# A change to a kernel

A Trainium2 kernel in raw Bass. Each change is traced through the code before it is run; then its result is given, and at the end why.

## The inputs

From the reference program:

~~~python
D_MODEL = 1024
BATCH = 1
SEQ = 256
DEPTH = 1
DEC_BATCH = 8
DEC_SEQ = 8
PAST_LEN = 2048
PAGE_SIZE = 128
N_META = 16
HA_HEADS = 4
HA_DK = 128
HA_DV = 128
HA_QK = HA_HEADS * HA_DK
HA_WIDTH = HA_HEADS * HA_DV
HA_IN = 2 * HA_QK + 2 * HA_WIDTH
HA_CHUNK = 64
HB_HEADS = 8
HB_HEAD = 64
HB_WIDTH = HB_HEADS * HB_HEAD
LORA_W = 64
LORA_A = 64
LORA_G = 128
RWKV_IN = 3 * HB_WIDTH + LORA_W + LORA_A + LORA_G
D_IN = HA_IN + RWKV_IN
MIX_WIDTH = HA_WIDTH + HB_WIDTH
PEER_HEADS = 8
N_KEYS = 128
N_EXPERTS = N_KEYS * N_KEYS
D_KEY = 256
PEER_TOPK = 16
PEER_BLOCK = 256
EPS = 1e-6
GN_EPS = 64e-5
kernel_name = 'hymba_hgrn2_rwkv7_peer_step'
_drawn_inputs = setup_inputs
def setup_inputs(seed: int = 0) -> dict:
    key = jax.random.key(seed)
    ks = iter(jax.random.split(key, 40))
    nrm = lambda shape, scale: scale * jax.random.normal(next(ks), shape, jnp.float32)
    return {
        'x_prompt': nrm((BATCH, SEQ, D_MODEL), 1.0),
        'x_sample': nrm((DEC_BATCH, DEC_SEQ, D_MODEL), 1.0),
        'state_hgrn': nrm((DEPTH, DEC_BATCH, HA_HEADS, HA_DK, HA_DV), 0.5),
        'state_rwkv': nrm((DEPTH, DEC_BATCH, HB_HEADS, HB_HEAD, HB_HEAD), 0.3),
        'state_shift': nrm((DEPTH, DEC_BATCH, RWKV_IN), 1.0),
        'meta_tokens': nrm((N_META, D_MODEL), 1.0),
        'norm1': 1.0 + nrm((DEPTH, D_MODEL), 0.02),
        'w_in': nrm((DEPTH, D_MODEL, D_IN), D_MODEL ** -0.5),
        'lb_theta': nrm((DEPTH + 1, HA_QK), 0.3),
        'hgrn_norm': 1.0 + nrm((DEPTH, HA_WIDTH), 0.02),
        'mu_shift': jax.random.uniform(next(ks), (DEPTH, RWKV_IN), jnp.float32),
        'w0': jax.random.uniform(next(ks), (DEPTH, HB_WIDTH), jnp.float32, -5.0, 0.5),
        'w_w2': nrm((DEPTH, LORA_W, HB_WIDTH), 0.05),
        'a0': nrm((DEPTH, HB_WIDTH), 0.1),
        'a_w2': nrm((DEPTH, LORA_A, HB_WIDTH), 0.05),
        'g_w2': nrm((DEPTH, LORA_G, HB_WIDTH), LORA_G ** -0.5),
        'k_k': 0.85 + nrm((DEPTH, HB_WIDTH), 0.05),
        'k_a': 1.0 + nrm((DEPTH, HB_WIDTH), 0.05),
        'r_k': nrm((DEPTH, HB_WIDTH), 0.1),
        'ln_w': 1.0 + nrm((DEPTH, HB_WIDTH), 0.02),
        'ln_b': nrm((DEPTH, HB_WIDTH), 0.01),
        'w_out': nrm((DEPTH, MIX_WIDTH, D_MODEL), 0.5 * MIX_WIDTH ** -0.5),
        'norm2': 1.0 + nrm((DEPTH, D_MODEL), 0.02),
        'peer_wq': nrm((DEPTH, D_MODEL, PEER_HEADS * D_KEY), D_MODEL ** -0.5),
        'peer_keys': nrm((DEPTH, 2, N_KEYS, D_KEY // 2), (D_KEY // 2) ** -0.5),
        'peer_u': nrm((DEPTH, N_EXPERTS, D_MODEL), D_MODEL ** -0.5),
        'peer_v': nrm((DEPTH, N_EXPERTS, D_MODEL), 0.5),
        'norm_f': 1.0 + nrm((D_MODEL,), 0.02),
    }
def setup_inputs(seed=0):
    import zlib
    import numpy as np
    out = dict(_drawn_inputs(seed))
    spreads = {}
    factors = {'hgrn_norm': 3.094, 'ln_w': 3.539, 'ln_b': 15.288, 'norm_f': 9.692}
    for name, (base, spread) in spreads.items():
        noise = np.random.default_rng([zlib.crc32(name.encode()), seed]).standard_normal(out[name].shape)
        drawn = base * np.exp(spread * noise) if base else spread * noise
        out[name] = jnp.asarray(drawn.astype(out[name].dtype))
    for name, factor in factors.items():
        out[name] = (out[name] * factor).astype(out[name].dtype)
    return out
~~~

## The kernel

This version passes the check below. Parts that the changes do not touch are left out, as marked.

~~~python
from contextlib import ExitStack
import numpy as np
import concourse.bass as bass
from concourse import mybir
ALU = mybir.AluOpType
ACT = mybir.ActivationFunctionType
AX = mybir.AxisListType.X
F32 = mybir.dt.float32
F32R = mybir.dt.float32r
U32 = mybir.dt.uint32
P = 128
D = 1024
KD = D // P
META, SEQ, NS, LS = 16, 256, 8, 8
# ... lines 15 to 21 left out
NT = SEQ + NS * LS
PT = [(0, 128), (128, 128), (256, 64)]
PH, NK, TOPK = 8, 128, 16
NBLK = NK
NMASK = 12
(M_ID, M_BU, M_BL, M_EU, M_SU, M_IU, M_TBU, M_TBL, M_TIU, M_HI, M_HO, M_B64) = range(NMASK)
def shape_constants():
# ... lines 29 to 45 left out
    col = np.arange(C)
# ... lines 47 to 58 left out
def build_program(nc, inp, out):
    with ExitStack() as whole:
        names = [0]
        def sem(name):
            names[0] += 1
            return whole.enter_context(nc.semaphore(f"{name}_{names[0]}"))
        def linker(eng, s):
            n = [0]
            def link(ins):
                n[0] += 1
                ins.then_inc(s, 1)
                eng.wait_ge(s, n[0])
            return link
        class Mem:
            def __init__(self):
                self.ctx = ExitStack()
            def sb(self, name, shape, dt=F32):
                names[0] += 1
                return self.ctx.enter_context(nc.sbuf_tensor(f"{name}_{names[0]}", shape, dt))
            def ps(self, name, shape):
                names[0] += 1
                return self.ctx.enter_context(nc.psum_tensor(f"{name}_{names[0]}", shape, F32))
            def free(self):
                self.ctx.close()
        base = Mem()
        ident = base.sb("identity", [P, P])
        iota = base.sb("iota", [P, P])
        feat = base.sb("feat", [P, NFEAT])
        epsc = base.sb("epsc", [P, 4])
        xh = base.sb("xh", [P, KD, NT], F32R)
        xl = base.sb("xl", [P, KD, NT], F32R)
        mask_mem = Mem()
        masks = mask_mem.sb("masks", [P, NMASK, P])
        misc = mask_mem.sb("misc", [P, NMISC])
        restart = misc[:, 0:C]
        seq9 = misc[:, C:C + 9]
        pat16 = misc[:, C + 9 + P:C + 9 + P + 144]
# ... lines 96 to 102 stand in the diff
        mixT = mix_mem.sb("mixT", [P, 8, C])
        zb_mem = Mem()
        zbT = zb_mem.sb("zbT", [P, FB, 289 + 9 * NS])
        za_mem = Mem()
        qT = za_mem.sb("qT", [P, HA, C])
        fT = za_mem.sb("fT", [P, HA, C])
        kT = za_mem.sb("kT", [P, HA, C])
        zoT = za_mem.sb("zoT", [P, HA, C])
        vtok = za_mem.sb("vtok", [P, 3, HA, P])
        in_mem = Mem()
        xnT = in_mem.sb("xnT", [P, KD, C])
        wslot = in_mem.sb("wslot", [P, 4, KD, P])
        wzi = in_mem.sb("wzi", [P, KD, 512])
# ... lines 116 to 118 left out
        t1 = Mem()
# ... lines 120 to 122 left out
        pst = t1.ps("pst", [P, 2, 4, P])
        x_in, c_in = sem("x_in"), sem("c_in")
        sq_done, rt_done, rstd_done, xn_done, dv1 = (sem(n) for n in ("sq", "rt", "rstd", "xn", "dv1"))
        tr_full, tr_free = sem("tr_full"), sem("tr_free")
        const_ready = sem("const_ready")
        with nc.Block() as block:
            @block.sync
            def _(sp):
                sp.dma_start(x[:], inp["x_rows"].rearrange("k p d -> p k d")).then_inc(x_in, 16)
                sp.dma_start(masks[:], inp["masks"]).then_inc(c_in, 16)
                sp.dma_start(misc[:], inp["misc"]).then_inc(c_in, 16)
                sp.dma_start(feat[:], inp["feat"]).then_inc(c_in, 16)
                sp.dma_start(ident[:], inp["masks"][:, M_ID]).then_inc(c_in, 16)
                sp.dma_start(iota[:], inp["misc"][:, C + 9:C + 9 + P]).then_inc(c_in, 16)
            @block.gpsimd
            def _(pool):
                pool.memset(epsc[:, 0:1], EPS).then_inc(const_ready, 1)
                pool.memset(epsc[:, 1:2], GN_EPS).then_inc(const_ready, 1)
                pool.memset(epsc[:, 2:3], 0.0).then_inc(const_ready, 1)
                pool.memset(zbT[:, :, 0:1], 0.0).then_inc(const_ready, 1)
# ... lines 143 to 192 left out
        with nc.Block() as block:
            @block.sync
            def _(sp):
                sp.dma_start(wzi[:], inp["w_zi"]).then_inc(zi_in, 16)
                sp.dma_start(shift0[:], inp["shift0"]).then_inc(sh_in, 16)
                for n in range(NF):
                    if n >= 4:
                        sp.wait_ge(z_full, 3 + n - 3)
                    sp.dma_start(wslot[:, n % 4], inp["w_tiles"][n]).then_inc(w_in_slot[n % 4], 16)
            @block.tensor
            def _(pe):
# ... lines 204 to 209 left out
                for n in range(NF):
                    bank = (n + 3) % 8
# ... lines 212 to 225 left out
            def _(act):
                act.wait_ge(a2, 1)
                act.activation(lbt[:, 2:4], lbt[:, 0:2], ACT.Exp).then_inc(a2, 1)
                for n, (kind, i) in enumerate(tiles):
                    bank = (n + 3) % 8
# ... lines 231 to 244 left out
            def _(dve):
# ... lines 246 to 264 left out
                for n, (kind, i) in enumerate(tiles[:12]):
                    bank = (n + 3) % 8
# ... lines 267 to 304 left out
            def _(pool):
                pool.memset(prod16[:], 0.0).then_inc(prod_zero, 1)
                pool.memset(prod8[:], 0.0).then_inc(prod_zero, 1)
                pool.memset(suf16[:], 1.0).then_inc(prod_zero, 1)
                pool.memset(suf8[:], 1.0).then_inc(prod_zero, 1)
# ... lines 310 to 393 left out
            def _(act):
                for i in range(3):
                    act.wait_ge(kt_full, i + 1)
                    act.activation(ktok[0:TW[i], i], psK[0:TW[i]], ACT.Copy).then_inc(kt_free, 1)
# ... lines 398 to 415 left out
            def _(sp):
                sp.dma_start(sth[:], inp["state_h"]).then_inc(hs_in, 16)
                sp.wait_ge(st_ready, NCH)
                sp.dma_start(out["hgrn_p"], sts[:, NCH - 1]).then_inc(hst_out, 16)
                sp.wait_ge(st_ready, NCH + 2 * HA)
                sp.dma_start(out["hgrn_s"], stn[:]).then_inc(hst_out, 16)
                sp.wait_ge(hst_out, 32)
# ... lines 423 to 462 left out
            def _(pool):
                for h in range(HA):
                    if h >= 2:
                        pool.wait_ge(kv_full, NCH + 2 * (h - 1))
                    pool.tensor_tensor(vexp[0:96, h % 2], vtok[0:96, 2, h:h + 1, :].to_broadcast([96, NS, P]),
                                       seq9[0:96, 0:NS].unsqueeze(2).to_broadcast([96, NS, P]), ALU.mult) \
                        .then_inc(vexp_ready, 1)
# ... lines 470 to 504 left out
            def _(act):
                for h in range(HA):
                    act.wait_ge(o_full, h + 1)
                    act.activation(osq[:, h], po[:, h, 0:C], ACT.Square).then_inc(sq_ready, 1)
                for h in range(HA):
                    act.wait_ge(ms_full, h + 1)
                    act.activation(rsh[:, 0, h], kv[:, h, 0:C], ACT.Sqrt, bias=epsc[:, 0:1], scale=1.0 / P).then_inc(rt_h, 1)
# ... lines 512 to 548 left out
        with nc.Block() as block:
            @block.sync
            def _(sp):
                sp.dma_start(lora[:], inp["lora"].rearrange("p (a f) -> p a f", a=2)).then_inc(lora_in, 16)
                sp.wait_ge(sh_done, 2)
                sp.dma_start(out["shift"], sh_out[:]).then_inc(shout, 16)
                sp.wait_ge(shout, 16)
# ... lines 556 to 566 left out
            def _(pe):
# ... lines 568 to 587 left out
                for n in range(9):
# ... lines 589 to 597 left out
                    src = zm[:, 8:12] if what == 0 else (Bh, Kh)[what - 1]
# ... lines 599 to 602 left out
            def _(act):
# ... lines 604 to 625 left out
                for n in range(9):
                    what, i = divmod(n, 3)
                    act.wait_ge(tok_full, n + 1)
                    src = psl[:, 4 + n % 2, :]
# ... lines 630 to 701 left out
        TT = m6.sb("TT", [P, 3, HB, P])
# ... lines 703 to 729 left out
        for i, q, name, _, _, _, who in ops:
# ... lines 731 to 734 left out
        with nc.Block() as block:
            @block.tensor
            def _(pe):
                for i in range(3):
                    w, cs = TW[i], slice(P * i, P * i + TW[i])
                    first = order6.index((i, 0, "N2"))
                    for n in range(NSC):
# ... lines 742 to 747 left out
                        bank = pb6[:, n % 8]
# ... lines 749 to 758 left out
                    for n, (_, q, name, lhs, rhs, dst, who) in enumerate(o for o in ops if o[0] == i):
# ... lines 760 to 767 left out
                        for m in range(4):
                            h = 4 * q + m
                            pick = lambda a: TT[0:w, i, h, 0:w] if a == "TT" else ident[0:w, 0:w] if a == "ident" \
# ... lines 771 to 777 left out
            def _(dve):
                dn = 0
                for i in range(3):
                    w = TW[i]
                    first = order6.index((i, 0, "N2"))
# ... lines 783 to 786 left out
                    for n in range(NSC):
                        dve.wait_ge(sc_full, NSC * i + n + 1)
                        bank = pb6[0:w, n % 8, :, 0:w]
# ... lines 790 to 814 left out
            def _(act):
                for i in range(3):
                    w = TW[i]
                    first = order6.index((i, 0, "N2"))
# ... lines 819 to 849 left out
        with nc.Block() as block:
# ... lines 851 to 956 left out
            def _(dve):
                pend = lambda c: pinc[:, :, c:c + 1].to_broadcast([P, 4, HN])
                for c in range(4):
# ... lines 960 to 968 left out
                    src = psSt[:, 0:256].rearrange("p (j v) -> p j v", j=4)
# ... lines 970 to 1027 left out
        with nc.Block() as block:
            @block.tensor
            def _(pe):
                for j in range(4):
                    pe.matmul(pmu[:, j, 0:C], masks[:, M_B64], yT[:, j], start=True, stop=True).then_inc(mu_full, 1)
                for j in range(4):
                    pe.wait_ge(ysq_ready, j + 1)
                    pe.matmul(pvar[:, j, 0:C], masks[:, M_B64], ysq[:, j], start=True, stop=True).then_inc(var_full, 1)
# ... lines 1036 to 1044 left out
            def _(dve):
                link = linker(dve, dv8)
                for j in range(4):
                    dve.wait_ge(mu_full, j + 1)
                    dve.scalar_tensor_tensor(out=yc[:, j], in0=pmu[:, j, 0:C], scalar=-1.0 / HN, in1=yT[:, j],
                                             op0=ALU.mult, op1=ALU.add).then_inc(c_ready, 1)
                dve.wait_ge(c_ready, 4)
                for j in range(4):
                    dve.wait_ge(sd_ready, j + 1)
                    link(dve.reciprocal(sd[:, j], sd[:, j]))
                    link(dve.tensor_tensor(yc[:, j], yc[:, j], sd[:, j], ALU.mult))
                    link(dve.tensor_scalar(yc[:, j], yc[:, j], col("ln_w", j), col("ln_b", j), ALU.mult, ALU.add))
                    link(dve.tensor_tensor(yc[:, j], yc[:, j], bonusT[:, j], ALU.add))
                    link(dve.tensor_tensor(mixT[:, 4 + j], yc[:, j], gT[:, j], ALU.mult))
        ps8.free()
        m7.free()
# ... lines 1061 to 1070 stand in the diff
        rs9 = m9.sb("rs9", [P, 16])
# ... lines 1072 to 1080 stand in the diff
            def _(sp):
                sp.dma_start(wo[:], inp["w_out"]).then_inc(wo_in, 16)
                sp.dma_start(x1[:], inp["x_rows"].rearrange("k p d -> p k d")).then_inc(x1_in, 16)
                for i in range(3):
                    sp.wait_ge(x1_ready, i + 1)
                    for a, b, c0 in KEEP[i]:
                        sp.dma_start(x1_dram[c0:c0 + b - a], x1[a:b, i]).then_inc(x1_saved, 16)
                sp.wait_ge(x1_saved, 64)
            @block.tensor
            def _(pe):
                pe.wait_ge(wo_in, 16)
                for i in range(3):
# ... lines 1093 to 1096 left out
                    ins.then_inc(mix_full, 1)
                for n in range(3 * KD):
                    i, j = divmod(n, KD)
                    if j == 0:
                        pe.wait_ge(rn9, i + 1)
                    if n % 4 == 0 and n >= 8:
                        pe.wait_ge(tr9_free, n // 4 - 1)
                    w = TW[i]
                    ins = pe.transpose(ptr[:, n // 4 % 2, n % 4, 0:w], x1[0:w, i, P * j:P * j + P], ident[0:w, 0:w])
# ... lines 1106 to 1108 left out
            def _(act):
                for i in range(3):
                    act.wait_ge(x1_ready, i + 1)
                    if i:
                        act.wait_ge(sq9d, i)
                    w = TW[i]
                    act.activation(sq9[0:w], x1[0:w, i], ACT.Square, accum_out=rs9[0:w, i:i + 1]).then_inc(sq9d, 1)
                    act.wait_ge(sq9d, i + 1)
                    act.activation(rs9[0:w, 3 + i:4 + i], rs9[0:w, i:i + 1], ACT.Sqrt, bias=epsc[0:w, 0:1],
                                   scale=1.0 / D).then_inc(rt9, 1)
            @block.vector
            def _(dve):
                dve.wait_ge(x1_in, 16)
                for i in range(3):
                    dve.wait_ge(mix_full, i + 1)
                    w = TW[i]
                    dve.tensor_tensor(x1[0:w, i], x1[0:w, i], pmix[0:w, 2 * i:2 * i + 2].rearrange("p a b -> p (a b)"),
                                      ALU.add).then_inc(x1_ready, 1)
                dve.wait_ge(x1_saved, 64)
                for i in range(3):
                    w = TW[i]
                    dve.wait_ge(rt9, i + 1)
                    dve.reciprocal(rs9[0:w, 6 + i:7 + i], rs9[0:w, 3 + i:4 + i]).then_inc(rc9, 1)
                dve.wait_ge(rc9, 3)
                for i in range(3):
                    w = TW[i]
                    dve.tensor_scalar(x1[0:w, i], x1[0:w, i], rs9[0:w, 6 + i:7 + i], None, ALU.mult).then_inc(rn9, 1)
                for n in range(3 * KD):
                    i, j = divmod(n, KD)
# ... lines 1138 to 1194 stand in the diff
                            pe.wait_ge(keys_in, 16)
                        pe.wait_ge(q_ready, m + 1)
                        if m >= 2:
                            pe.wait_ge(s_ready, m - 1)
                        for i, (c0, w) in enumerate(PT):
# ... lines 1200 to 1233 stand in the diff
                        for g in range(groups):
                            ins = dve.max(values(g)[:, e], source(g))
                        link(ins)
                        for g in range(groups):
                            ins = dve.max_index(index(g)[:, e], values(g)[:, e], source(g))
                        link(ins)
                        if half == 0:
                            for g in range(groups):
# ... lines 1242 to 1407 stand in the diff
        lo = [ring.sb(f"lo{u}", [P, 4, P], F32R) for u in range(4)]
        ch = [xh[:, s] for s in range(2)]
        cl = [xl[:, s] for s in range(2)]
        ps13 = Mem()
        acc = ps13.ps("acc", [P, KD, 512])
        v_in = [sem(f"v_in{u}") for u in range(4)]
        v_hi, v_lo, v_mm, c_hi, c_lo = (sem(n) for n in ("v_hi", "v_lo", "v_mm", "c_hi", "c_lo"))
        with nc.Block() as block:
            @block.sync
            def _(sp):
                def step(i, first):
                    for u in range(4):
                        if not first:
                            sp.wait_ge(v_lo, 4 * i + (u - 3))
                        src = inp["v"][bass.ds(2 * i + u // 2, 1), :, 512 * (u % 2):512 * (u % 2) + 512]
                        sp.dma_start(raw[u][:], src.rearrange("b p n -> p (b n)")).then_inc(v_in[u], 16)
                step(0, True)
                with sp.Fori(1, STEPS) as i:
                    step(i, False)
            @block.scalar
            def _(act):
                def step(i, first):
                    for u in range(4):
                        act.wait_ge(v_in[u], 16 * i + 16)
                        if not first:
# ... lines 1433 to 1441 left out
            def _(dve):
                def step(i):
# ... lines 1444 to 1453 left out
            def _(pe):
                def step(i, first, last):
                    for u in range(4):
# ... lines 1457 to 1459 left out
                        begin, end = first and u < 2, last and u >= 2
# ... lines 1461 to 1503 left out
            def _(pe):
                pe.wait_ge(o_taken, KD)
                for i, (c0, w) in enumerate(PT):
                    for j in range(KD):
                        ins = pe.transpose(acc[0:w, 2 * i + j // 4, P * (j % 4):P * (j % 4) + P], oT[:, j, c0:c0 + w], ident[:])
                    ins.then_inc(y_full14, 1)
# ... lines 1510 to 1570 left out
def kernel(**inputs):
# ... lines 1572 to 1575 left out
    inp = {k: nc.dram_tensor(f"in_{k}", v.shape, mybir.dt.from_np(v.dtype), kind="ExternalInput").ap()
# ... lines 1577 to 1592 left out
~~~

## The check

Each version is built for the chip and then run in the instruction-level simulator with its race detector on. The run must end, and the outputs must be finite and agree with the reference within bounds. A version can fail by a data race, a semaphore race, a deadlock, NaN or inf, wrong values, a read of memory that it has not written, or a refusal by the build. The simulator fills memory that was never written with NaN and refuses most reads of bytes that still belong to an earlier tile.

## Change 1, to the kernel above

~~~diff
--- before.py
+++ after.py
@@ -96,7 +96,6 @@
         pat8 = misc[:, C + 9 + P + 144:C + 9 + P + 288]
         ones = misc[:, C + 9 + P + 288:C + 9 + P + 288 + P]
         x1_dram = nc.dram_tensor("x1_scratch", [NT, D], F32).ap()
-        rt_dram = nc.dram_tensor("rt_scratch", [P, 3, NT], F32).ap()
         def col(name, i=0, n=1):
             return feat[:, FEAT[name] + i:FEAT[name] + i + n]
         mix_mem = Mem()
@@ -1061,10 +1060,7 @@
         m6.free()
         y_mem.free()
         zb_mem.free()
-        rt_mem = Mem()
-        RT = rt_mem.sb("RT", [P, 3, NT])
         m9 = Mem()
-        x2T = m9.sb("x2T", [P, KD, NT])
         wo = m9.sb("wo", [P, 8, D])
         x1 = m9.sb("x1", [P, 3, D])
         sq9 = m9.sb("sq9", [P, D])
@@ -1072,9 +1068,9 @@
         ps9 = Mem()
         pmix = ps9.ps("pmix", [P, 6, 512])
         ptr = ps9.ps("ptr", [P, 2, 4, P])
-        x1_in, wo_in, mix_full, x1_ready, sq9d, rt9, rc9, rn9, tr9_full, tr9_free, x1_saved = (
+        x1_in, wo_in, mix_full, x1_ready, sq9d, rt9, rc9, rn9, tr9_full, tr9_free, x1_saved, xh_done = (
             sem(n) for n in ("x1_in", "wo_in", "mix_full", "x1_ready", "sq9d", "rt9", "rc9", "rn9", "tr9_full", "tr9_free",
-                             "x1_saved"))
+                             "x1_saved", "xh_done"))
         KEEP = [[(META, P, 0)], [(0, P, P - META)], [(0, 16, 240), (32, 96, 256)]]
         with nc.Block() as block:
             @block.sync
@@ -1138,57 +1134,197 @@
                     if n % 4 == 0:
                         dve.wait_ge(tr9_full, n // 4 + 1)
                     for a, b, c0 in KEEP[i]:
-                        ins = dve.tensor_scalar(x2T[:, j, c0:c0 + b - a], ptr[:, n // 4 % 2, n % 4, a:b],
+                        ins = dve.tensor_scalar(xh[:, j, c0:c0 + b - a], ptr[:, n // 4 % 2, n % 4, a:b],
                                                 col("norm2", j), None, ALU.mult)
                     if n % 4 == 3:
+                        ins.then_inc(xh_done, 1)
+                        dve.wait_ge(xh_done, n // 4 + 1)
+                        for m in range(n - 3, n + 1):
+                            for a, b, c0 in KEEP[i]:
+                                ins = dve.scalar_tensor_tensor(out=xl[:, m % KD, c0:c0 + b - a],
+                                                               in0=ptr[:, m // 4 % 2, m % 4, a:b], scalar=col("norm2", m % KD),
+                                                               in1=xh[:, m % KD, c0:c0 + b - a], op0=ALU.mult,
+                                                               op1=ALU.subtract)
                         ins.then_inc(tr9_free, 1)
         ps9.free()
-        m10 = Mem()
-        sc = m10.sb("sc", [P, 3, 16, NK])
-        wqs = m10.sb("wqs", [P, 3, KD, P])
-        qpT = m10.sb("qpT", [P, 2, NT])
-        keysT = m10.sb("keysT", [P, 2, NK])
-        top = m10.sb("top", [P, 16, TOPK])
-        topi = m10.sb("topi", [P, 16, TOPK], U32)
-        topf = m10.sb("topf", [P, 16, TOPK])
-        cand = m10.sb("cand", [P, PH, TOPK, TOPK])
-        best = m10.sb("best", [P, PH, TOPK])
-        flat = m10.sb("flat", [P, PH, TOPK], U32)
-        rank = m10.sb("rank", [P, 2, PH, TOPK], U32)
-        rankf = m10.sb("rankf", [P, 2, PH, TOPK])
-        pick = m10.sb("pick", [P, PH, TOPK, TOPK])
-        picked = m10.sb("picked", [P, 3, 3, P])
-        gsum = m10.sb("gsum", [P, 2, PH])
+        m9.free()
+        mix_mem.free()
+        mask_mem.free()
+        NQ, NA = 16, 48
+        NG = NBLK - NA
+        assert 4 * NG == NT and NA % 2 == 0
+        big_mem = Mem()
+        hid = big_mem.sb("hid", [P, NBLK, NT])
+        hflat = hid[:].rearrange("p b t -> p (b t)")
+        ring = Mem()
+        raw = [ring.sb(f"raw{r}", [P, 2, 256]) for r in range(4)]
+        hi = [ring.sb(f"hi{u}", [P, 2, P], F32R) for u in range(4)]
+        lo = [ring.sb(f"lo{u}", [P, 2, P], F32R) for u in range(4)]
+        wide = lambda a: a[:].rearrange("p k n -> p (k n)")
+        RT = ring.sb("RT", [P, 3, NT])
+        act_h = [ring.sb(f"act_h{q}", [P, NT]) for q in range(2)]
+        oh1 = [ring.sb(f"oh1_{s}", [P, 2, NK]) for s in range(2)]
+        oh2 = [ring.sb(f"oh2_{s}", [P, 2, NK]) for s in range(2)]
+        at = [(NBLK * NT)]
+        def scratch(*shape):
+            n = int(np.prod(shape))
+            at[0] -= n
+            names_ = "abcd"[:len(shape)]
+            flat = hflat[:, at[0]:at[0] + n]
+            if len(shape) == 1:
+                return flat
+            return flat.rearrange(f"p ({' '.join(names_)}) -> p {' '.join(names_)}", **dict(zip(names_, shape)))
+        sc = scratch(3, NQ, NK)
+        qpT = scratch(2, NT)
+        keysT = scratch(2, NK)
+        top = scratch(16, TOPK)
+        topi = scratch(16, TOPK).bitcast(U32)
+        topf = scratch(16, TOPK)
+        cand = scratch(PH, TOPK, TOPK)
+        best = scratch(3, PH, TOPK)
+        flat = scratch(PH, TOPK).bitcast(U32)
+        rank = scratch(2, PH, TOPK).bitcast(U32)
+        rankf = scratch(2, PH, TOPK)
+        pick = scratch(2, PH, TOPK, TOPK)
+        picked = scratch(3, 3, P)
+        gsum = scratch(2, PH)
+        CLEAN = NA * NT
+        DIRTY = at[0]
+        assert DIRTY > CLEAN
         ps10 = Mem()
-        pq = ps10.ps("pq", [P, 2, 512])
+        ph = ps10.ps("ph", [P, 2, 512])
         pss = ps10.ps("pss", [P, 2, 4, P])
-        ptp = ps10.ps("ptp", [P, 3, 512])
-        wq_in = [sem(f"wq_in{i}") for i in range(3)]
-        keys_in, q_full, q_ready, s_full, s_ready, dv10, e10, pk_ready, pt_full, rt_ready, split_ready, rt_saved = (
-            sem(n) for n in ("keys_in", "q_full", "q_ready", "s_full", "s_ready", "dv10", "e10", "pk_ready", "pt_full",
-                             "rt_ready", "split_ready", "rt_saved"))
+        ptp = ps10.ps("ptp", [P, 4, P])
+        pg = ps10.ps("pg", [P, 2, 4, NK])
+        t_in = [sem(f"t_in{r}") for r in range(4)]
+        (keys_in, t_hi, lo_dve, lo_pool, t_mm, q_ready, s_full, s_ready, dv10, e_in, e_out, pk_ready, pt_full, rt_ready,
+         ones_set, ones_set_dve, h_done, g_done, h_used, oh_ready, g_mm, g_used) = (sem(n) for n in (
+             "keys_in", "t_hi", "lo_dve", "lo_pool", "t_mm", "q_ready", "s_full", "s_ready", "dv10", "e_in", "e_out",
+             "pk_ready", "pt_full", "rt_ready", "ones_set", "ones_set_dve", "h_done", "g_done", "h_used", "oh_ready", "g_mm", "g_used"))
         NEG = -3.0e38
+        QU = 4 * NQ
         with nc.Block() as block:
             @block.sync
             def _(sp):
-                sp.dma_start(keysT[:], inp["keysT"]).then_inc(keys_in, 16)
-                for n in range(16):
-                    if n >= 3:
-                        sp.wait_ge(q_full, n - 2)
-                    sp.dma_start(wqs[:, n % 3], inp["w_q"][n]).then_inc(wq_in[n % 3], 16)
-                sp.wait_ge(rt_ready, 3)
-                sp.dma_start(rt_dram, RT[:]).then_inc(rt_saved, 16)
-                sp.wait_ge(rt_saved, 16)
+                sp.dma_start(keysT, inp["keysT"]).then_inc(keys_in, 16)
+                for n in range(2 * NQ):
+                    if n >= 4:
+                        sp.wait_ge(lo_dve, 2 * (n - 3))
+                    sp.dma_start(wide(raw[n % 4]), inp["w_q"][n // 2, :, 4 * (n % 2):4 * (n % 2) + 4, :]
+                                 .rearrange("p k n -> p (k n)")).then_inc(t_in[n % 4], 16)
+                def block_half(b, r):
+                    src = inp["uT"][bass.ds(b, 1), :, 4 * (r % 2):4 * (r % 2) + 4, :]
+                    sp.dma_start(wide(raw[r]), src.rearrange("b p k n -> p (b k n)")).then_inc(t_in[r], 16)
+                for r in range(4):
+                    sp.wait_ge(lo_dve, QU - 6 + 2 * r)
+                    block_half(r // 2, r)
+                with sp.Fori(1, NA // 2) as i:
+                    for r in range(4):
+                        sp.wait_ge(lo_pool, 8 * i + (2 * r - 6))
+                        block_half(2 * i + r // 2, r)
+                for r in range(4):
+                    sp.wait_ge(lo_pool, 4 * NA - 6 + 2 * r)
+                    block_half(NA + r // 2, r)
+                with sp.Fori(1, NG // 2) as i:
+                    for r in range(4):
+                        sp.wait_ge(t_mm, QU + 4 * NA + 8 * i + (2 * r - 6))
+                        block_half(2 * i + (NA + r // 2), r)
+            @block.gpsimd
+            def _(pool):
+                pool.memset(hflat[:, CLEAN:DIRTY], 1.0).then_inc(ones_set, 1)
+                def low(u, n):
+                    pool.wait_ge(t_hi, n)
+                    pool.tensor_tensor(wide(lo[u % 4]), raw[u // 2][:, u % 2], wide(hi[u % 4]),
+                                       ALU.subtract).then_inc(lo_pool, 1)
+                with pool.Fori(0, NA // 2) as i:
+                    for u in range(8):
+                        low(u, QU + 8 * i + (u + 1))
+                pool.wait_ge(rt_ready, 3)
+                pool.memset(hflat[:, DIRTY:DIRTY + (NBLK * NT - DIRTY) // 2], 1.0).then_inc(ones_set, 1)
+                with pool.Fori(0, NG // 2) as i:
+                    for u in range(1, 8, 2):
+                        low(u, QU + 4 * NA + 8 * i + (u + 1))
+            @block.scalar
+            def _(act):
+                def high(u, landed, n, reuse=True):
+                    if u % 2 == 0:
+                        act.wait_ge(t_in[u // 2], landed)
+                    if reuse:
+                        act.wait_ge(t_mm, n - 3)
+                    act.activation(wide(hi[u % 4]), raw[u // 2][:, u % 2], ACT.Copy).then_inc(t_hi, 1)
+                for n in range(NQ + 1):
+                    if n < NQ:
+                        for u in range(4):
+                            m = 4 * n + u
+                            high(m % 8, 16 * (n // 2 + 1), m, m >= 4)
+                    if n >= 1:
+                        m = n - 1
+                        act.wait_ge(t_mm, 4 * n)
+                        if m >= 2:
+                            act.wait_ge(s_full, m - 1)
+                        act.activation(qpT[:, m % 2], ph[:, m % 2, 0:NT], ACT.Copy).then_inc(q_ready, 1)
+                    if n >= 2:
+                        m = n - 2
+                        act.wait_ge(s_full, m + 1)
+                        act.activation(sc[:, 0:2, m], pss[:, m % 2, 0:2], ACT.Copy)
+                        act.activation(sc[0:64, 2, m], pss[0:64, m % 2, 2], ACT.Copy).then_inc(s_ready, 1)
+                m = NQ - 1
+                act.wait_ge(s_full, m + 1)
+                act.activation(sc[:, 0:2, m], pss[:, m % 2, 0:2], ACT.Copy)
+                act.activation(sc[0:64, 2, m], pss[0:64, m % 2, 2], ACT.Copy).then_inc(s_ready, 1)
+                def gelu(b, q, quarters):
+                    act.wait_ge(t_mm, quarters)
+                    act.activation(hid[:, bass.ds(b, 1), :].rearrange("p b t -> p (b t)"), ph[:, q, 0:NT],
+                                   ACT.Gelu).then_inc(h_done, 1)
+                def step_a(i, first):
+                    for u in range(8):
+                        high(u, 16 * (NQ // 2 + 1) + 16 * i, QU + 8 * i + u)
+                        if u == 1 and not first:
+                            gelu(2 * i - 1, 1, QU + 8 * i)
+                        if u == 5:
+                            gelu(2 * i, 0, QU + 8 * i + 4)
+                step_a(0, True)
+                with act.Fori(1, NA // 2) as i:
+                    step_a(i, False)
+                gelu(NA - 1, 1, QU + 4 * NA)
+                act.wait_ge(e_in, 3)
+                act.activation(best, best, ACT.Exp).then_inc(e_out, 1)
+                def gelu_b(q, quarters, used):
+                    act.wait_ge(t_mm, quarters)
+                    if used is not None:
+                        act.wait_ge(h_used, used)
+                    act.activation(act_h[q][:], ph[:, q, 0:NT], ACT.Gelu).then_inc(g_done, 1)
+                def step_b(i, first, second):
+                    q0 = QU + 4 * NA
+                    for u in range(8):
+                        high(u, 16 * (NQ // 2 + 1 + NA // 2) + 16 * i, q0 + 8 * i + u)
+                        if u == 1 and not first:
+                            gelu_b(1, q0 + 8 * i, None if second else 2 * i - 2)
+                        if u == 5:
+                            gelu_b(0, q0 + 8 * i + 4, None if first else 2 * i - 1)
+                step_b(0, True, False)
+                step_b(1, False, True)
+                with act.Fori(2, NG // 2) as i:
+                    step_b(i, False, False)
+                gelu_b(1, QU + 4 * NBLK, NG - 2)
             @block.tensor
             def _(pe):
-                for n in range(17):
-                    if n < 16:
-                        pe.wait_ge(wq_in[n % 3], 16 * (n // 3 + 1))
+                def quarter(o, u, sub):
+                    s = u % 4
+                    for k in range(2):
+                        c = 2 * sub + k
+                        begin, end = c == 0, c == KD - 1
+                        pe.matmul(o, hi[s][:, k], xh[:, c], start=begin, stop=False)
+                        pe.matmul(o, hi[s][:, k], xl[:, c], start=False, stop=False)
+                        ins = pe.matmul(o, lo[s][:, k], xh[:, c], start=False, stop=end)
+                    ins.then_inc(t_mm, 1)
+                for n in range(NQ + 1):
+                    if n < NQ:
                         if n >= 2:
                             pe.wait_ge(q_ready, n - 1)
-                        for k in range(KD):
-                            ins = pe.matmul(pq[:, n % 2, 0:NT], wqs[:, n % 3, k], x2T[:, k], start=k == 0, stop=k == KD - 1)
-                        ins.then_inc(q_full, 1)
+                        for u in range(4):
+                            pe.wait_ge(lo_dve, 4 * n + u + 1)
+                            quarter(ph[:, n % 2, 0:NT], u, u)
                     if n:
                         m = n - 1
                         if m == 0:
@@ -1200,34 +1336,54 @@
                             ins = pe.matmul(pss[0:w, m % 2, i], qpT[:, m % 2, c0:c0 + w], keysT[:, m % 2], start=True,
                                             stop=True)
                         ins.then_inc(s_full, 1)
+                def step_a(i, first):
+                    for u in range(8):
+                        if u % 4 == 0 and not first:
+                            pe.wait_ge(h_done, 2 * i + (u // 4 - 1))
+                        pe.wait_ge(lo_pool, 8 * i + (u + 1))
+                        quarter(ph[:, u // 4, 0:NT], u, u % 4)
+                step_a(0, True)
+                with pe.Fori(1, NA // 2) as i:
+                    step_a(i, False)
+                pe.wait_ge(pk_ready, 3)
                 for i, (c0, w) in enumerate(PT):
-                    pe.wait_ge(pk_ready, i + 1)
+                    if i:
+                        pe.wait_ge(rt_ready, i)
                     for k in range(3):
-                        ins = pe.transpose(ptp[:, k, c0:c0 + w], picked[0:w, i, k], ident[0:w, 0:w])
+                        ins = pe.transpose(ptp[:, k, 0:w], picked[0:w, i, k], ident[0:w, 0:w])
                     ins.then_inc(pt_full, 1)
-            @block.scalar
-            def _(act):
-                for n in range(17):
-                    if n < 16:
-                        act.wait_ge(q_full, n + 1)
-                        if n >= 2:
-                            act.wait_ge(s_full, n - 1)
-                        act.activation(qpT[:, n % 2], pq[:, n % 2, 0:NT], ACT.Copy).then_inc(q_ready, 1)
-                    if n:
-                        m = n - 1
-                        act.wait_ge(s_full, m + 1)
-                        act.activation(sc[:, 0:2, m], pss[:, m % 2, 0:2], ACT.Copy)
-                        act.activation(sc[0:64, 2, m], pss[0:64, m % 2, 2], ACT.Copy).then_inc(s_ready, 1)
-                act.activation(xh[:], x2T[:], ACT.Copy).then_inc(split_ready, 1)
-                for i, (c0, w) in enumerate(PT):
-                    act.wait_ge(e10, 2 * i + 1)
-                    act.activation(best[0:w], best[0:w], ACT.Exp).then_inc(e10, 1)
+                def step_b(i, first):
+                    for q in range(2):
+                        if not first:
+                            pe.wait_ge(g_used, 2 * i + (q - 1))
+                        for s in range(2):
+                            pe.wait_ge(oh_ready, 4 * i + (2 * q + s + 1))
+                            for t in range(2):
+                                ins = pe.matmul(pg[:, q, 2 * s + t], oh2[s][:, t], oh1[s][:, t], start=True, stop=True)
+                            ins.then_inc(g_mm, 1)
+                        if first:
+                            pe.wait_ge(h_done, NA - 1 + q)
+                        else:
+                            pe.wait_ge(g_done, 2 * i + (q - 1))
+                        for u in range(4):
+                            if u % 2 == 0:
+                                pe.wait_ge(lo_dve, QU + 4 * i + (2 * q + u // 2 + 1))
+                            else:
+                                pe.wait_ge(lo_pool, 4 * NA + 4 * i + (2 * q + u // 2 + 1))
+                            quarter(ph[:, q, 0:NT], u, u)
+                step_b(0, True)
+                with pe.Fori(1, NG // 2) as i:
+                    step_b(i, False)
             @block.vector
             def _(dve):
                 link = linker(dve, dv10)
-                dve.wait_ge(s_ready, 16)
-                dve.wait_ge(split_ready, 1)
-                dve.tensor_tensor(xl[:], x2T[:], xh[:], ALU.subtract)
+                def low(u, n):
+                    dve.wait_ge(t_hi, n)
+                    dve.tensor_tensor(wide(lo[u % 4]), raw[u // 2][:, u % 2], wide(hi[u % 4]),
+                                      ALU.subtract).then_inc(lo_dve, 1)
+                for n in range(QU):
+                    low(n % 8, n + 1)
+                dve.wait_ge(s_ready, NQ)
                 def top16(values, index, source, groups):
                     for half in range(2):
                         e = slice(8 * half, 8 * half + 8)
@@ -1242,166 +1398,89 @@
                                 ins = dve.match_replace(out=source(g), in_to_replace=values(g)[:, e], in_values=source(g),
                                                         imm_value=NEG)
                             link(ins)
+                dve.memset(best, 0.0).then_inc(ones_set_dve, 1)
+                dve.wait_ge(ones_set_dve, 1)
                 for i, (c0, w) in enumerate(PT):
                     top16(lambda g: top[0:w, g], lambda g: topi[0:w, g], lambda g: sc[0:w, i, g], 16)
                     dve.tensor_copy(topf[0:w], topi[0:w])
                     pairs = top[0:w].rearrange("p (h a) k -> p h a k", a=2)
                     link(dve.tensor_tensor(cand[0:w], pairs[:, :, 0, :].unsqueeze(3).to_broadcast([w, PH, TOPK, TOPK]),
                                            pairs[:, :, 1, :].unsqueeze(2).to_broadcast([w, PH, TOPK, TOPK]), ALU.add))
-                    top16(lambda g: best[0:w, g], lambda g: flat[0:w, g],
+                    top16(lambda g: best[0:w, i, g], lambda g: flat[0:w, g],
                           lambda g: cand[0:w, g].rearrange("p a b -> p (a b)"), PH)
-                    link(dve.tensor_copy(gsum[0:w, 0], best[0:w, :, 0]))
-                    dve.tensor_tensor(best[0:w], best[0:w], gsum[0:w, 0].unsqueeze(2).to_broadcast([w, PH, TOPK]),
-                                      ALU.subtract).then_inc(e10, 1)
+                    link(dve.tensor_copy(gsum[0:w, 0], best[0:w, i, :, 0]))
+                    dve.tensor_tensor(best[0:w, i], best[0:w, i], gsum[0:w, 0].unsqueeze(2).to_broadcast([w, PH, TOPK]),
+                                      ALU.subtract).then_inc(e_in, 1)
                     dve.tensor_single_scalar(rank[0:w, 0], flat[0:w], 4, ALU.logical_shift_right)
                     link(dve.tensor_single_scalar(rank[0:w, 1], flat[0:w], TOPK - 1, ALU.bitwise_and))
                     link(dve.tensor_copy(rankf[0:w], rank[0:w]))
+                    keys = lambda a: topf[0:w].rearrange("p (h a) k -> p h a k", a=2)[:, :, a, :].unsqueeze(2)
+                    four = [w, PH, TOPK, TOPK]
                     for a in range(2):
-                        keys = topf[0:w].rearrange("p (h a) k -> p h a k", a=2)[:, :, a, :].unsqueeze(2)
-                        link(dve.tensor_tensor(pick[0:w], rankf[0:w, a].unsqueeze(3).to_broadcast([w, PH, TOPK, TOPK]),
-                                               iota[0:w, 0:TOPK].unsqueeze(1).unsqueeze(1).to_broadcast([w, PH, TOPK, TOPK]),
-                                               ALU.is_equal))
-                        link(dve.tensor_tensor(pick[0:w], pick[0:w], keys.to_broadcast([w, PH, TOPK, TOPK]), ALU.mult))
-                        link(dve.tensor_reduce(picked[0:w, i, a].rearrange("p (h k) -> p h k", h=PH), pick[0:w], AX, ALU.add))
-                    dve.wait_ge(e10, 2 * i + 2)
-                    link(dve.tensor_reduce(gsum[0:w, 0], best[0:w], AX, ALU.add))
+                        ins = dve.tensor_tensor(pick[0:w, a], rankf[0:w, a].unsqueeze(3).to_broadcast(four),
+                                                iota[0:w, 0:TOPK].unsqueeze(1).unsqueeze(1).to_broadcast(four), ALU.is_equal)
+                    link(ins)
+                    for a in range(2):
+                        ins = dve.tensor_tensor(pick[0:w, a], pick[0:w, a], keys(a).to_broadcast(four), ALU.mult)
+                    link(ins)
+                    for a in range(2):
+                        ins = dve.tensor_reduce(picked[0:w, i, a].rearrange("p (h k) -> p h k", h=PH), pick[0:w, a], AX, ALU.add)
+                    link(ins)
+                for i, (c0, w) in enumerate(PT):
+                    if i == 0:
+                        dve.wait_ge(e_out, 1)
+                    link(dve.tensor_reduce(gsum[0:w, 0], best[0:w, i], AX, ALU.add))
                     link(dve.reciprocal(gsum[0:w, 1], gsum[0:w, 0]))
-                    dve.tensor_tensor(picked[0:w, i, 2].rearrange("p (h k) -> p h k", h=PH), best[0:w],
+                    dve.tensor_tensor(picked[0:w, i, 2].rearrange("p (h k) -> p h k", h=PH), best[0:w, i],
                                       gsum[0:w, 1].unsqueeze(2).to_broadcast([w, PH, TOPK]), ALU.mult).then_inc(pk_ready, 1)
-                    dve.wait_ge(pk_ready, i + 1)
-                dve.wait_ge(pt_full, 3)
-                for k in range(3):
-                    dve.tensor_copy(RT[:, k], ptp[:, k, 0:NT]).then_inc(rt_ready, 1)
+                for i, (c0, w) in enumerate(PT):
+                    dve.wait_ge(pt_full, i + 1)
+                    dve.tensor_copy(RT[:, :, c0:c0 + w], ptp[:, 0:3, 0:w]).then_inc(rt_ready, 1)
+                dve.wait_ge(rt_ready, 3)
+                dve.memset(hflat[:, DIRTY + (NBLK * NT - DIRTY) // 2:], 1.0).then_inc(ones_set_dve, 1)
+                dve.wait_ge(ones_set_dve, 2)
+                dve.wait_ge(ones_set, 2)
+                dve.wait_ge(h_done, NA)
+                def times_gates(t0, q, group):
+                    dve.wait_ge(g_mm, group)
+                    h = hid[:, :, bass.ds(t0, 4)]
+                    dve.tensor_tensor(h, h, pg[:, q].rearrange("p t k -> p k t"), ALU.mult).then_inc(g_used, 1)
+                def times_hidden(b, q, done):
+                    dve.wait_ge(g_done, done)
+                    h = hid[:, bass.ds(b, 1), :].rearrange("p b t -> p (b t)")
+                    dve.tensor_tensor(h, h, act_h[q][:], ALU.mult).then_inc(h_used, 1)
+                def step_b(i, first):
+                    for q in range(2):
+                        none = first and q == 0
+                        for s in range(2):
+                            if not none:
+                                dve.wait_ge(g_mm, 4 * i + (2 * q + s - 1))
+                            t0 = 8 * i + (4 * q + 2 * s)
+                            for t in range(2):
+                                dve.tensor_scalar(oh1[s][:, t], iota[:], RT[:, 0, bass.ds(t0 + t, 1)],
+                                                  RT[:, 2, bass.ds(t0 + t, 1)], ALU.is_equal, ALU.mult)
+                            dve.tensor_tensor(oh2[s][:], iota[:].unsqueeze(1).to_broadcast([P, 2, NK]),
+                                              RT[:, 1, bass.ds(t0, 2)].unsqueeze(2).to_broadcast([P, 2, NK]),
+                                              ALU.is_equal).then_inc(oh_ready, 1)
+                        low(4 * q, QU + 4 * NA + 8 * i + (4 * q + 1))
+                        if not none:
+                            if not (first and q == 1):
+                                dve.wait_ge(h_used, 2 * i + (q - 1))
+                            times_gates(8 * i + (4 * q - 4), 1 - q, 4 * i + 2 * q)
+                        low(4 * q + 2, QU + 4 * NA + 8 * i + (4 * q + 3))
+                        if not none:
+                            dve.wait_ge(g_used, 2 * i + q)
+                            times_hidden(2 * i + (NA + q - 1), 1 - q, 2 * i + q)
+                step_b(0, True)
+                with dve.Fori(1, NG // 2) as i:
+                    step_b(i, False)
+                dve.wait_ge(h_used, NG - 1)
+                times_gates(NT - 4, 1, 2 * NG)
+                dve.wait_ge(g_used, NG)
+                times_hidden(NBLK - 1, 1, NG)
         ps10.free()
-        m10.free()
-        m9.free()
-        rt_mem.free()
-        mix_mem.free()
-        mask_mem.free()
-        big_mem = Mem()
-        hid = big_mem.sb("hid", [P, NBLK, NT])
-        ring = Mem()
-        raw = [ring.sb(f"raw{u}", [P, 512]) for u in range(4)]
-        hi = [ring.sb(f"hi{u}", [P, 4, P], F32R) for u in range(4)]
-        lo = [ring.sb(f"lo{u}", [P, 4, P], F32R) for u in range(4)]
-        wide = lambda a: a[:].rearrange("p k n -> p (k n)")
-        ps11 = Mem()
-        ph = ps11.ps("ph", [P, 2, 512])
-        u_in = [sem(f"u_in{u}") for u in range(4)]
-        u_hi, u_lo, u_mm, h_done = (sem(n) for n in ("u_hi", "u_lo", "u_mm", "h_done"))
+        ring.free()
         STEPS = NBLK // 2
-        with nc.Block() as block:
-            @block.sync
-            def _(sp):
-                def step(i, first):
-                    for u in range(4):
-                        if not first:
-                            sp.wait_ge(u_lo, 4 * i + (u - 3))
-                        src = inp["uT"][bass.ds(2 * i + u // 2, 1), :, 4 * (u % 2):4 * (u % 2) + 4, :]
-                        sp.dma_start(raw[u][:], src.rearrange("b p k n -> p (b k n)")).then_inc(u_in[u], 16)
-                step(0, True)
-                with sp.Fori(1, STEPS) as i:
-                    step(i, False)
-            @block.scalar
-            def _(act):
-                def gelu(b, bank, count):
-                    act.wait_ge(u_mm, count)
-                    act.activation(hid[:, bass.ds(b, 1), :].rearrange("p b t -> p (b t)"), ph[:, bank, 0:NT],
-                                   ACT.Gelu).then_inc(h_done, 1)
-                def step(i, first):
-                    for u in range(4):
-                        act.wait_ge(u_in[u], 16 * i + 16)
-                        if not first:
-                            act.wait_ge(u_mm, 4 * i + (u - 3))
-                        act.activation(wide(hi[u]), raw[u][:], ACT.Copy).then_inc(u_hi, 1)
-                        if u == 1 and not first:
-                            gelu(2 * i - 1, 1, 4 * i)
-                        if u == 3:
-                            gelu(2 * i, 0, 4 * i + 2)
-                step(0, True)
-                with act.Fori(1, STEPS) as i:
-                    step(i, False)
-                gelu(NBLK - 1, 1, 2 * NBLK)
-            @block.vector
-            def _(dve):
-                def step(i):
-                    for u in range(4):
-                        dve.wait_ge(u_hi, 4 * i + (u + 1))
-                        dve.tensor_tensor(wide(lo[u]), raw[u][:], wide(hi[u]), ALU.subtract).then_inc(u_lo, 1)
-                with dve.Fori(0, STEPS) as i:
-                    step(i)
-            @block.tensor
-            def _(pe):
-                def step(i, first):
-                    for u in range(4):
-                        if u % 2 == 0 and not first:
-                            pe.wait_ge(h_done, 2 * i + (u // 2 - 1))
-                        pe.wait_ge(u_lo, 4 * i + (u + 1))
-                        for k in range(4):
-                            o, c = ph[:, u // 2, 0:NT], 4 * (u % 2) + k
-                            begin, end = c == 0, c == KD - 1
-                            pe.matmul(o, hi[u][:, k], xh[:, c], start=begin, stop=False)
-                            pe.matmul(o, hi[u][:, k], xl[:, c], start=False, stop=False)
-                            ins = pe.matmul(o, lo[u][:, k], xh[:, c], start=False, stop=end)
-                        ins.then_inc(u_mm, 1)
-                step(0, True)
-                with pe.Fori(1, STEPS) as i:
-                    step(i, False)
-        ps11.free()
-        ring.free()
-        m12 = Mem()
-        RT = m12.sb("RT2", [P, 3, NT])
-        oh1 = [m12.sb(f"oh1_{s}", [P, 4, NK]) for s in range(2)]
-        oh2 = [m12.sb(f"oh2_{s}", [P, 4, NK]) for s in range(2)]
-        ps12 = Mem()
-        pg = ps12.ps("pg", [P, 2, 4, NK])
-        r_in, oh_ready, g_full, g_used = (sem(n) for n in ("r_in", "oh_ready", "g_full", "g_used"))
-        GROUPS = NT // 4
-        with nc.Block() as block:
-            @block.sync
-            def _(sp):
-                sp.dma_start(RT[:], rt_dram).then_inc(r_in, 16)
-            @block.vector
-            def _(dve):
-                dve.wait_ge(r_in, 16)
-                def times(t0, s, count):
-                    dve.wait_ge(g_full, count)
-                    h = hid[:, :, bass.ds(t0, 4)]
-                    dve.tensor_tensor(h, h, pg[:, s].rearrange("p t k -> p k t"), ALU.mult).then_inc(g_used, 1)
-                def step(i, first):
-                    for s in range(2):
-                        if not first:
-                            dve.wait_ge(g_full, 2 * i + (s - 1))
-                        for t in range(4):
-                            at = 8 * i + 4 * s + t
-                            dve.tensor_scalar(oh1[s][:, t], iota[:], RT[:, 0, bass.ds(at, 1)], RT[:, 2, bass.ds(at, 1)],
-                                                    ALU.is_equal, ALU.mult)
-                        keys = RT[:, 1, bass.ds(8 * i + 4 * s, 4)]
-                        dve.tensor_tensor(oh2[s][:], iota[:].unsqueeze(1).to_broadcast([P, 4, NK]),
-                                          keys.unsqueeze(2).to_broadcast([P, 4, NK]), ALU.is_equal).then_inc(oh_ready, 1)
-                        if s == 1:
-                            times(8 * i, 0, 2 * i + 1)
-                        elif not first:
-                            times(8 * i - 4, 1, 2 * i)
-                step(0, True)
-                with dve.Fori(1, GROUPS // 2) as i:
-                    step(i, False)
-                times(NT - 4, 1, GROUPS)
-            @block.tensor
-            def _(pe):
-                def step(i, first):
-                    for s in range(2):
-                        pe.wait_ge(oh_ready, 2 * i + (s + 1))
-                        if not first:
-                            pe.wait_ge(g_used, 2 * i + (s - 1))
-                        for t in range(4):
-                            ins = pe.matmul(pg[:, s, t], oh2[s][:, t], oh1[s][:, t], start=True, stop=True)
-                        ins.then_inc(g_full, 1)
-                step(0, True)
-                with pe.Fori(1, GROUPS // 2) as i:
-                    step(i, False)
-        ps12.free()
-        m12.free()
         ring = Mem()
         raw = [ring.sb(f"raw{u}", [P, 512]) for u in range(4)]
         hi = [ring.sb(f"hi{u}", [P, 4, P], F32R) for u in range(4)]
~~~

### Trace

1. Hunks in order.
- `rt_dram`, `RT` (old pool) and `x2T` go. Phase 9 writes `xh` and `xl` straight from `ptr`; new semaphore `xh_done`.
- `hid` moves earlier, and routing scratch is carved out of it. The new ring holds `raw`, `hi`, `lo`, `RT`, `act_h`, `oh1`, `oh2`. PSUM holds `ph`, `pss`, `ptp`, `pg`.
- One block now does queries (16 tiles), phase A (48 blocks) and phase B (80 blocks with gates), with sync, Pool, ACT, PE and DVE streams.
- Routing batches `best` and `pick`, and one Exp serves all three token tiles.
- The separate up-projection and gate blocks go.

2. Phase 9. At n=3, i=0, `xh[:, j, ...]` is written for j=0..3, then `dve.wait_ge(xh_done, 1)`, then m=0..3 compute `ptr*norm2 - xh` into `xl`. Is `ptr` released too early? `tr9_free` now sits on the last `xl` op. Group n-3..n never crosses an i, since 4 divides 8; the last n=23 waits `xh_done` 6, the sixth increment. KEEP columns 0..111, 112..239, 240..255 and 256..319 cover NT=320. Both buffers are fully written.

3. Space. `hid` 128*320*4 = 163840 bytes. Ring: raw 8192, hi 4096, lo 4096, RT 3840, act_h 2560, oh1 2048, oh2 2048, together 26880. Base without `feat`: 512+512+16+10240+10240 = 21520. The sum is 212240. The Trainium skill's SBUF page gives about 208 KiB usable, leaving about 600 bytes, or about 150 columns of `feat`. NFEAT's value is left out; the per-feature vectors among the inputs come to roughly 80 columns, about 320 bytes. It appears to fit, with a small margin. PSUM: 2+2+1+2 = 7 banks.

4. Scratch. Sizes: 6144+640+256+256+256+256+2048+384+128+256+256+4096+1152+16 = 16144, so DIRTY = 40960-16144 = 24816, above CLEAN = 15360. Phase A's GELU writes stay below 15360. Does a memset to 1.0 trample live scratch? The Pool second memset waits `rt_ready` 3, the DVE one likewise. `rt_ready` follows `pt_full` (PE has read `picked`), which follows Exp; `s_ready` 16 covers `qpT`, `keysT`, `sc`. The halves meet at 32888, and Pool's first memset covers 15360..24816. All 80 later blocks become ones, and DVE waits `ones_set` 2 and `ones_set_dve` 2.

5. Query ring. Half n waits `lo_dve` 2(n-3); at n=4 that is 2, both quarters of half 0. ACT quarter m=9 uses raw[0], landed 16*(2//2+1)=32, the second load of slot 0. `t_mm >= m-3` frees hi[m%4] and, through `t_hi`, lo. PE needs `lo_dve` 4n+u+1, DVE produces m+1. Tile n's bank n%2 waits `q_ready` n-1. ACT at n waits `s_full` n-1, produced in PE trip n-1, which needs `q_ready` n-1 from ACT trip n-1: no cycle. Last: ACT n=16 gives `q_ready` 16; PE scores 15 needs `s_ready` 14, produced in ACT trip 15; the tail copy waits `s_full` 16.

6. Phase A. Loads r wait `lo_dve` 58+2r, the last user of that slot. In the loop at i=1, r=0 wait `lo_pool` 2, the two quarters of half 0. ACT landed: Q loads each slot 8 times, so 144+16i. GELU at i=1,u=1 is block 1, `t_mm` 72; PE u=0 at i=1 waits `h_done` 1 and u=4 waits 2, given by ACT's u=1 of that trip. Last trip i=23: Pool's count reaches 192 = 4*NA. Pool's operands are SBUF only, as the skill's PSUM rule requires.

7. Routing. Exp reads all of `best`, [128,3,8,16], though tile 2 has only 64 rows: the new `dve.memset(best, 0.0)` writes the rest, and the wait precedes top16. `e_in` reaches 3, Exp gives `e_out`, then sums run per tile. Between `e_in` steps `best[i]` is untouched. Pick reuse: reduces of both a are followed by a link before the next is_equal. ACT reaches Exp after block 47; PE waits `pk_ready` 3 only after finishing A, and DVE does not need either to go on earlier. Transposes of tile i>0 wait `rt_ready` i, so the single `ptp` bank is not read while written.

8. Phase B, trip 0. DVE sets oh slots 0 and 1 (`oh_ready` 2), low(0), low(2). PE makes pg[0], `g_mm` 2, waits `h_done` 47, takes quarters from `lo_dve` 65 and 66 and `lo_pool` 193 and 194. DVE q=1 waits `g_mm` 1 and 2 for slot reuse, then low(4), which needs high(4), `t_mm` q0+1: available. times_gates(0) has `g_mm` 2. low(6) needs high(6), after gelu_b(0) at q0+4: PE has all four quarters. times_hidden(48) waits `g_used` 1, `g_done` 1.

9. Phase B, trip 1. DVE q=0: `g_mm` 3 and 4, `h_used` 1, times_gates(4, bank 1, 4). ACT u=1 gelu_b(1) needs q0+8, all lows already issued; low(2) follows it. times_hidden(49, 1) waits `g_done` 2. PE q=0 waits `g_used` 1 and `g_done` 1; q=1 waits `g_used` 2 from DVE's q=0. ACT u=5 waits `h_used` 1 for act_h[0]. From trip 2 u=1 waits `h_used` 2i-2, the earlier reader of act_h[1]. No loop among ACT, DVE, PE and Pool appears.

10. End. `g_mm` is 4*40 = 160 = 2*NG; times_gates(316) is the 80th `g_used`; times_hidden(127) waits `g_done` 80, whose last ACT wait is `h_used` 78, block index 77 in that buffer. Every token group meets every block once, and every block from 48 gets its GELU once. In-place updates alternate under `g_used` and `h_used`. Reloads at i>=1 wait `t_mm`, which implies both lo engines and ACT have read raw.

11. PSUM sharing: PE writes pg[q] while DVE reads pg[1-q], ph likewise with ACT, separate banks. Each pg slot is a single start/stop matmul, so nothing accumulates across groups. Every semaphore of the changed blocks has one incrementing engine, or one slot of serialized DMAs.

12. Weighing: no fault was found. The riskiest access is the in-place overwrite of scratch inside `hid`, closed by `pool.wait_ge(rt_ready, 3)` and DVE's `ones_set` wait. The residual risks are the thin SBUF margin and a builder rule on Pool's F32R output, on which the Trainium skill does not say. The forecast is a pass.

Verdict before the run: it passes the check (chance of passing: 77 in 100).

### Result

The version passed the check.

## Why change 1 passed

A near version failed with a data race:

~~~text
RaceCondition: Single-core race (core 0)
READ(hid_210) without proper synchronization with prior op WRITE(hid_210) which is DVE instruction #1033, but this READ is only synchronized with DVE instructions through #1031.
Prior Instruction I-5619 : DVE TensorTensor wait:S[g_done_255]>=1 out=[dt.float32@hid_210_set+15360:[[40960, 128], [1, 320]]] in=[dt.float32@hid_210_set+15360:[[40960, 128], [1, 320]], dt.float32@act_h0_224_set:[[320, 128], [1, 320]]] op=AluOpType.mult  update:S[h_used_256]++1
[cut]
~~~

From that version to this one:

~~~diff
--- before.py
+++ after.py
@@ -1466,5 +1466,5 @@
                         if not none:
                             if not (first and q == 1):
-                                dve.wait_ge(h_used, 2 * i + (q - 2))
+                                dve.wait_ge(h_used, 2 * i + (q - 1))
                             times_gates(8 * i + (4 * q - 4), 1 - q, 4 * i + 2 * q)
                         low(4 * q + 2, QU + 4 * NA + 8 * i + (4 * q + 3))
~~~

In phase B, `times_hidden` rewrites one block of `hid` in place, and the next `times_gates` reads four token columns of every block through `hid[:, :, bass.ds(t0, 4)]`. Both run on DVE, but issue order alone does not count as synchronization: the message reports a DVE write that a later read was not ordered after.

The line that holds is `dve.wait_ge(h_used, 2 * i + (q - 1))`. The first `times_hidden` comes at i=0, q=1 and gives `h_used` 1. At i=1, q=0 the wait is for 1, and at i=1, q=1 for 2, so each `times_gates` waits for every earlier `times_hidden`. At i=0, q=1 none exists, and the wait is skipped. After the loop, `dve.wait_ge(h_used, NG - 1)` covers the 79 done so far.

The near version waited for `2 * i + (q - 2)`: 0 at i=1, q=0, which holds nothing. Its message names a write to `hid` at offset 15360 = 48*320, block 48, after `g_done` 1, with `h_used` incremented. That is the first `times_hidden`. The unsynchronized read is likely the `times_gates` at i=1, q=0; its instruction is cut. The reverse order is kept by `dve.wait_ge(g_used, 2 * i + q)`.

The trace in hindsight. The forecast was right. Steps 9 and 10 decided it: step 9 gives `h_used` 1 before the second `times_gates`, and step 10 says the in-place updates alternate under `g_used` and `h_used`. The trace did not single this wait out; step 12 named the scratch overwrite as riskiest.

Step 11 is false in "one slot of serialized DMAs": `x1_saved` takes four DMAs (1+1+2 in `KEEP`) with no wait on `x1_saved` between them, only waits for the total 64 afterwards.

Step 3 rested on a guess of about 80 columns for the left-out NFEAT. The pass settles that the space fits, and that the build and simulator accept Pool's F32R output. It settles nothing about the chip.

To carry over. When a loop alternates two in-place updates of overlapping parts of one buffer on the same engine, count how many of each have been issued before every trip, and check that each wait asks for exactly the latest one.
